# Output-projection start of the conformer layer: first weight half split on GpSimd, squares and residual placement reordered on ScalarE

A Trainium2 kernel in raw Bass, reviewed for correctness before it was run.

## The reference

~~~python
import math
import jax, jax.numpy as jnp
from jax import lax
import numpy as np
D_MODEL = 2048
BATCH = 1
SEQ = 256
DEPTH = 2
CHUNK = 64
N_A = DEPTH // 2
N_B = DEPTH - N_A
CONV_WIDTH = 31
SB_HEADS = 16
SB_HEAD_DIM = D_MODEL // SB_HEADS
Q_BLOCK = 128
PEER_HEADS = 8
N_KEYS = 128
N_EXPERTS = N_KEYS * N_KEYS
PEER_TOPK = 16
D_QUERY = 256
D_QHALF = D_QUERY // 2
TOKEN_BLOCK = 128
ALPHA = (2.0 * DEPTH) ** 0.25
DEEPNORM_BETA = (8.0 * DEPTH) ** -0.25
LN_EPS = 1e-5
kernel_name = "yoco_conformer_stickbreaking_peer"
def layer_norm(x, g, b):
    xf = x.astype(jnp.float32)
    mu = jnp.mean(xf, axis=-1, keepdims=True)
    var = jnp.mean(jnp.square(xf - mu), axis=-1, keepdims=True)
    y = (xf - mu) * lax.rsqrt(var + LN_EPS)
    return (y * g + b).astype(x.dtype)
def conformer_conv(x, w_in, b_in, w_dw, b_dw, ln_g, ln_b, w_out, b_out):
    h = x @ w_in + b_in
    a, gate = jnp.split(h, 2, axis=-1)
    h = a * jax.nn.sigmoid(gate)
    h = lax.conv_general_dilated(
        h, w_dw.astype(h.dtype), window_strides=(1,), padding=[(CONV_WIDTH - 1, 0)],
        dimension_numbers=("NWC", "WIO", "NWC"), feature_group_count=D_MODEL) + b_dw
    h = layer_norm(h, ln_g, ln_b)
    h = jax.nn.swish(h)
    return h @ w_out + b_out
def split_heads(t):
    b, s, _ = t.shape
    return t.reshape(b, s, SB_HEADS, SB_HEAD_DIM).transpose(0, 2, 1, 3)
def stick_breaking_attention(q, k, v):
    seq = q.shape[2]
    scale = SB_HEAD_DIM ** -0.5
    outs = []
    for blk in range(seq // Q_BLOCK):
        t0, t1 = blk * Q_BLOCK, (blk + 1) * Q_BLOCK
        qb = q[:, :, t0:t1]
        kb = k[:, :, :t1]
        vb = v[:, :, :t1]
        z = jnp.einsum("bhtd,bhsd->bhts", qb, kb,
                       preferred_element_type=jnp.float32) * scale
        t_idx = t0 + jnp.arange(Q_BLOCK)[:, None]
        s_idx = jnp.arange(t1)[None, :]
        mask = s_idx < t_idx
        log_one_minus = jnp.where(mask, jax.nn.log_sigmoid(-z), 0.0)
        log_rest = lax.cumsum(log_one_minus, axis=3, reverse=True) - log_one_minus
        att = jnp.where(mask, jnp.exp(jax.nn.log_sigmoid(z) + log_rest), 0.0)
        outs.append(jnp.einsum("bhts,bhsd->bhtd", att.astype(vb.dtype), vb))
    return jnp.concatenate(outs, axis=2)
def peer(x, w_q, sub_keys, u_tab, v_tab):
    b, s, d = x.shape
    n_tok = b * s
    xt = x.reshape(n_tok, d)
    q = (xt @ w_q).reshape(n_tok, PEER_HEADS, 2, D_QHALF)
    sc = jnp.einsum("thcd,hckd->thck", q, sub_keys,
                    preferred_element_type=jnp.float32)
    top_s, top_i = lax.top_k(sc, PEER_TOPK)
    cand_s = (top_s[:, :, 0, :, None] + top_s[:, :, 1, None, :]).reshape(
        n_tok, PEER_HEADS, PEER_TOPK * PEER_TOPK)
    cand_e = (top_i[:, :, 0, :, None] * N_KEYS + top_i[:, :, 1, None, :]).reshape(
        n_tok, PEER_HEADS, PEER_TOPK * PEER_TOPK)
    best_s, best_j = lax.top_k(cand_s, PEER_TOPK)
    experts = jnp.take_along_axis(cand_e, best_j, axis=-1)
    gates = jax.nn.softmax(best_s, axis=-1).astype(x.dtype)
    n_blk = n_tok // TOKEN_BLOCK
    def block_fn(args):
        xb, eb, gb = args
        u = u_tab[eb]
        h = jnp.einsum("thkd,td->thk", u, xb)
        coef = gb * jax.nn.gelu(h, approximate=False)
        return jnp.einsum("thk,thkd->td", coef, v_tab[eb])
    out = lax.map(block_fn, (xt.reshape(n_blk, TOKEN_BLOCK, d),
                             experts.reshape(n_blk, TOKEN_BLOCK, PEER_HEADS, PEER_TOPK),
                             gates.reshape(n_blk, TOKEN_BLOCK, PEER_HEADS, PEER_TOPK)))
    return out.reshape(b, s, d)
def setup_inputs(seed: int = 0) -> dict:
    key = jax.random.key(seed)
    ks = jax.random.split(key, 20)
    D = D_MODEL
    f32 = jnp.float32
    nrm = lambda k, shape, scale: jax.random.normal(k, shape, f32) * scale
    return {
        "x": jax.random.normal(ks[0], (BATCH, SEQ, D), f32),
        "conv_w_in": nrm(ks[1], (N_A, D, 2 * D), D ** -0.5),
        "conv_b_in": nrm(ks[2], (N_A, 2 * D), 0.02),
        "conv_w_dw": nrm(ks[3], (N_A, CONV_WIDTH, 1, D), CONV_WIDTH ** -0.5),
        "conv_b_dw": nrm(ks[4], (N_A, D), 0.02),
        "conv_ln_g": 1.0 + nrm(ks[5], (N_A, D), 0.02),
        "conv_ln_b": nrm(ks[6], (N_A, D), 0.02),
        "conv_w_out": nrm(ks[7], (N_A, D, D), D ** -0.5 * DEEPNORM_BETA),
        "conv_b_out": nrm(ks[8], (N_A, D), 0.02),
        "attn_w_kv": jnp.concatenate([
            nrm(ks[9], (D, D), D ** -0.5),
            nrm(ks[10], (D, D), D ** -0.5 * DEEPNORM_BETA)], axis=1),
        "attn_w_q": nrm(ks[11], (N_B, D, D), D ** -0.5),
        "attn_w_o": nrm(ks[12], (N_B, D, D), D ** -0.5 * DEEPNORM_BETA),
        "peer_w_q": nrm(ks[13], (DEPTH, D, PEER_HEADS * D_QUERY), D ** -0.5),
        "peer_sub_keys": nrm(ks[14], (DEPTH, PEER_HEADS, 2, N_KEYS, D_QHALF), D_QHALF ** -0.5),
        "peer_u": nrm(ks[15], (DEPTH, N_EXPERTS, D), D ** -0.5),
        "peer_v": nrm(ks[16], (DEPTH, N_EXPERTS, D), DEEPNORM_BETA),
        "ln_g": 1.0 + nrm(ks[17], (DEPTH, 2, D), 0.02),
        "ln_b": nrm(ks[18], (DEPTH, 2, D), 0.02),
    }
def reference(x, conv_w_in, conv_b_in, conv_w_dw, conv_b_dw, conv_ln_g, conv_ln_b,
              conv_w_out, conv_b_out, attn_w_kv, attn_w_q, attn_w_o,
              peer_w_q, peer_sub_keys, peer_u, peer_v, ln_g, ln_b):
    k_shared = None
    v_shared = None
    for i in range(DEPTH):
        if i < N_A:
            y = conformer_conv(x, conv_w_in[i], conv_b_in[i], conv_w_dw[i], conv_b_dw[i],
                               conv_ln_g[i], conv_ln_b[i], conv_w_out[i], conv_b_out[i])
        else:
            j = i - N_A
            q = split_heads(x @ attn_w_q[j])
            o = stick_breaking_attention(q, k_shared, v_shared)
            b, _, s, _ = o.shape
            y = o.transpose(0, 2, 1, 3).reshape(b, s, D_MODEL) @ attn_w_o[j]
        x = layer_norm(ALPHA * x + y, ln_g[i, 0], ln_b[i, 0])
        x = layer_norm(ALPHA * x + peer(x, peer_w_q[i], peer_sub_keys[i], peer_u[i], peer_v[i]),
                       ln_g[i, 1], ln_b[i, 1])
        if i == N_A - 1:
            kv = x @ attn_w_kv
            k_part, v_part = jnp.split(kv, 2, axis=-1)
            k_shared = split_heads(k_part)
            v_shared = split_heads(v_part)
    return x
_drawn_inputs = setup_inputs
def setup_inputs(seed=0):
    import zlib
    import numpy as np
    out = dict(_drawn_inputs(seed))
    spreads = {}
    factors = {}
    for name, (base, spread) in spreads.items():
        noise = np.random.default_rng([zlib.crc32(name.encode()), seed]).standard_normal(out[name].shape)
        drawn = base * np.exp(spread * noise) if base else spread * noise
        out[name] = __import__('jax').numpy.asarray(drawn.astype(out[name].dtype))
    for name, factor in factors.items():
        out[name] = (out[name] * factor).astype(out[name].dtype)
    return out
~~~

## The kernel before

This version passed the check below.

Parts that the change does not touch are left out, as marked.

~~~python
from contextlib import ExitStack
import concourse.bass as bass
from concourse import mybir
F32 = mybir.dt.float32
F32R = mybir.dt.float32r
U32 = mybir.dt.uint32
F8 = mybir.dt.float8e4
ALU = mybir.AluOpType
ACT = mybir.ActivationFunctionType
AX_X = mybir.AxisListType.X
P = 128
LN_EPS = 1e-5
TOPK = 16
RING = 4
U_RING = 8
TURNED = (0, 4)
G_RING = 6
D_RING = 4
BATCH = 4
SETS = 4
PAIR = 2
FIRST_ADDS = 32
OPEN_GATHERS = 48
LAST = 12
DOUBLE = 2
EARLY = 8
PLACED = 7
ROOMS = 4
LN_STEPS = 13
LN_HEAD = 9
ROUTING = (("keys", 0, 0, 1), ("pairs", 0, 0, 1), ("keys", 0, 1, 2), ("pairs", 0, 1, 2), ("part", 0, 0, 2),
# ... lines 32 to 36 left out
PART_STEPS = 16
PAIR_ROWS = 4
PAIR_COLS = 4
PAIRS = PAIR_ROWS * TOPK + (TOPK - PAIR_ROWS) * PAIR_COLS
PILOT = 4
PE_TAPS = 3
LAST_TAPS = 10
PAIRED = 12
CH_GROUPS = ((0, 1), (1, 4), (4, 8), (8, 12), (12, 16))
def build(nc, x, conv_w_in, conv_b_in, conv_w_dw, conv_b_dw, conv_ln_g, conv_ln_b, conv_w_out, conv_b_out,
          attn_w_kv, attn_w_q, attn_w_o, peer_w_q, peer_sub_keys, peer_u, peer_v, ln_g, ln_b, out):
    _, S, D = x.shape
    KC = D // P
    TB = S // P
    W = conv_w_dw.shape[1]
    PAD = W - 1
    HEADS = D // P
    LAYERS, PH, _, NKEY, DQ = peer_sub_keys.shape
    HC = PH * 2
    NEXP = peer_u.shape[1]
    SLOTS = PH * TOPK
    GROUPS = SLOTS // U_RING
    RING_GROUPS = TB * GROUPS - 1
# ... lines 60 to 65 left out
    DOTTED = [s for s in range(U_RING) if s not in TURNED]
    NT, ND = len(TURNED), len(DOTTED)
    HALF = D // 2
    TILES = TB * SLOTS
    ADDS = TILES - LAST // TB
    BATCHES = P // BATCH
    ROUNDS = P // (SETS * PAIR)
    LOOP_ADDS = (TILES - LAST) // (2 * G_RING) * 2 * G_RING
    V_COPIES = (LOOP_ADDS - OPEN_GATHERS) // G_RING
    ALPHA = (2.0 * LAYERS) ** 0.25
    SCALE = float(P) ** -0.5
# ... lines 77 to 83 left out
    ROUTE_STEPS = sum(route_steps(r[0], r[3] - r[2]) for r in ROUTING)
    Q = D // 512
    PANELS = 8
    assert TB == 2 and KC == 16 and Q == 4 and NKEY == P and DQ == P and HC == KC and EARLY == U_RING
    P_OUT, P_WQ = 2 * PANELS, [3 * PANELS, 8 * PANELS]
    P_K, P_V, P_Q, P_O = 4 * PANELS, 5 * PANELS, 6 * PANELS, 7 * PANELS
    HALVES = 2 * PANELS
    DVE_TAPS = W - PE_TAPS
    CHUNK_STEPS = DVE_TAPS + 2
    def first_half(n):
        return 2 * (n - P_OUT)
    IN_HALVES = 2 * P_OUT
    U_OUT, U_WQ = first_half(P_OUT), [first_half(n) for n in P_WQ]
    U_K, U_V, U_Q, U_O = first_half(P_K), first_half(P_V), first_half(P_Q), first_half(P_O)
    TOKEN_MAJOR = (range(U_OUT, U_OUT + HALVES), range(U_V, U_V + HALVES), range(U_O, U_O + HALVES))
    with ExitStack() as ctx:
        def sb(name, shape, dt=F32):
            return ctx.enter_context(nc.sbuf_tensor(name, shape, dt))
        def sem(name):
            return ctx.enter_context(nc.semaphore(name))
        ps = ctx.enter_context(nc.psum_tensor("ps", [P, 8, 512], F32))
# ... lines 105 to 119 left out
        NB_IN = 2 * KC
# ... lines 121 to 201 left out
        AW = S + P
# ... lines 203 to 276 left out
        def landed(n):
            return (n - P_OUT) // 2 + 1
        def raw_half(u):
            slot, m = (u // 2) % 2, u % 2
            if any(u in r for r in TOKEN_MAJOR):
                return panel_tok(slot)[:, m, :]
            return panel_chan(slot)[:, :, m * P:(m + 1) * P]
        def half_as(buf, u):
            v = buf[:, u % 2, :]
            return v if any(u in r for r in TOKEN_MAJOR) else v.rearrange("p (c n) -> p c n", c=KC)
        def buffer_free(u):
            return IN_HALVES + u - 1
        def chunk_taps(c):
# ... lines 290 to 358 left out
        def _(sp):
# ... lines 360 to 381 left out
            RT = W * KC // 4
# ... lines 383 to 389 left out
            def load_split(w, n, p, token_major=False, col=0):
# ... lines 391 to 393 left out
                elif n >= P_K + 2 or n < P_K:
                    sp.wait_ge(w_split, 2 * (local - 1))
                if token_major:
                    to, src = panel_tok(local % 2), by_columns(w)[:, 2 * p:2 * p + 2, col:col + D]
# ... lines 398 to 406 left out
            def load_v(layer):
# ... lines 408 to 410 left out
                for k in range(D_RING):
                    sp.wait_ge(set_weighed, act_weighed(layer, (k + 1) * (ROUNDS // D_RING)))
                    sp.wait_ge(set_weighed_pool, pool_weighed(layer, (k + 1) * (ROUNDS // D_RING)))
                    sp.wait_ge(d_used, layer * NKEY + k + 1)
                    sp.dma_start(all_v[:, k, :], rows[k * P:(k + 1) * P, HALF:D]).then_inc(v_all[k], 16)
                with sp.Fori(1, full) as i:
                    for k in range(D_RING):
                        sp.wait_ge(d_used, i * D_RING + (layer * NKEY + k + 1))
                        sp.dma_start(all_v[:, k, :], rows[bass.ds(i * (D_RING * P) + k * P, P), HALF:D]).then_inc(v_all[k], 16)
                sp.wait_ge(mix_taken, 2 + BATCHES * TB * (layer + 1))
                for k in range(D_RING):
                    if k == 2:
                        sp.wait_ge(d_used, D_RING + layer * NKEY + 2 * HALF // P)
                    row = full * D_RING + k
                    sp.dma_start(last_row(k), rows[row * P:(row + 1) * P, HALF:D]).then_inc(v_last[k], 16)
                sp.wait_ge(d_used, D_RING + layer * NKEY + full * D_RING)
                load_rows(2 * layer + 1)
# ... lines 428 to 444 left out
            for tb in range(TB):
                for half in range(2):
                    sp.wait_ge(ln_steps[3], row_done(3, tb, 2 * half + 1))
                    cols = slice(half * (D // 2), (half + 1) * (D // 2))
                    sp.dma_start(out[0, tb * P:(tb + 1) * P, cols], x_tok[:, tb, cols]).then_inc(stored, 16)
            sp.wait_ge(stored, 16 * TB * 2)
        @block.gpsimd
        def _(pool):
# ... lines 453 to 465 left out
            pool.tensor_scalar(alpha_ident[:, :], ident[:, :], ALPHA, None, ALU.mult).then_inc(consts, 1)
            def split_half(u):
                pool.wait_ge(w_rounded, u + 1)
                pool.wait_ge(proj, buffer_free(u))
                whole = u in TOKEN_MAJOR[0]
                for q in range(Q):
                    part = slice(q * 512, (q + 1) * 512) if whole else (slice(None), slice(q * Q, (q + 1) * Q))
                    last = pool.tensor_tensor(out=half_as(w_lo, u)[:, part] if whole else half_as(w_lo, u)[:, part[1], :],
                                              in0=raw_half(u)[:, part] if whole else raw_half(u)[:, part[1], :],
                                              in1=(half_as(w_hi, u)[:, part] if whole else half_as(w_hi, u)[:, part[1], :]).bitcast(F32),
                                              op=ALU.subtract)
                last.then_inc(w_split, 1)
            def add_pair(n):
                pool.wait_ge(squared, n + 1)
                if n > 1:
                    pool.wait_ge(paired_sum, n - 1)
                pool.tensor_tensor(out=paired, in0=conv_pair[:, :, 0, :] if n == 1 else paired,
                                   in1=conv_pair[:, :, n, :], op=ALU.add).then_inc(paired_sum, 1)
            for u in range(IN_HALVES):
                pool.wait_ge(in_rounded, u + 1)
                if u >= 2:
                    pool.wait_ge(proj, u - 1)
                for q in range(Q):
                    ks = slice(q * Q, (q + 1) * Q)
                    last = pool.tensor_tensor(out=in_half(w_lo, u)[:, ks, :], in0=in_raw(u)[:, ks, :],
                                              in1=in_half(w_hi, u)[:, ks, :].bitcast(F32), op=ALU.subtract)
                last.then_inc(in_split, 1)
                if u % 2 and u // 2 > KC // 2 + 2:
                    add_pair(u // 2 - KC // 2 - 2)
            for n in range(KC // 2 - 2, PAIRED):
                add_pair(n)
            def shift_rows(n):
                pool.wait_ge(rows_loaded, 32 * (n + 1))
                for q in range(Q):
                    cols = slice(q * 512, (q + 1) * 512)
                    pool.wait_ge(row_scaled, shared_row_done(n, q))
                    pool.tensor_tensor(out=x_tok[:, 0, cols], in0=x_tok[:, 0, cols], in1=ln_rows[:, 1, cols],
                                       op=ALU.add).then_inc(row_shifted, 1)
            for layer in range(LAYERS):
                pool.wait_ge(w_split, U_WQ[layer])
                shift_rows(2 * layer)
                def copy_numbers(half, tb, slots, copies):
                    pool.tensor_copy(index_now[:, half, :], index[:, tb, slots]).then_inc(index_copied, 1)
                    pool.wait_ge(index_copied, copies)
                    pool.sem_inc(pool_tick, 1)
                def issue(tile, half, s, landed_in):
                    pool.indirect_dma_start(
                        tile, None, u_tab, bass.IndirectOffsetOnAxis(ap=index_now[:, half, s:s + 1], axis=0)).then_inc(landed_in, 16)
                def gather_tile(half, s, turns, uses):
                    if s in TURNED:
                        pool.wait_ge(u_turned, turns + (2 * TURNED.index(s) + 2))
                    else:
                        pool.wait_ge(u_used, uses + (DOTTED.index(s) + 1))
                    pool.sem_inc(pool_tick, 1)
                    issue(u_tile(s), half, s, u_row[s])
                def gather_group(tb, group, half, i=None):
                    n = ring_group(layer, tb) + group
                    copies = layer * (RING_GROUPS - 1 + V_COPIES) + tb * GROUPS + group - 1
                    slot = group * U_RING
                    if i is None:
                        copy_numbers(half, tb, slice(slot, slot + U_RING), copies)
                    else:
# ... lines 528 to 542 left out
                def next_half(u):
                    pool.wait_ge(w_split, U_WQ[layer] + u)
                    split_half(U_WQ[layer] + u)
                for u in range(8):
# ... lines 547 to 554 left out
                gather_early(7, EARLY)
                pool.wait_ge(w_split, U_WQ[layer] + HALVES - 2)
                gather_first(0, 2)
                next_half(HALVES - 1)
                pool.wait_ge(w_split, U_WQ[layer] + HALVES)
                gather_first(2, 4)
                pool.wait_ge(proj, 2 * (P_WQ[layer] + PANELS))
                gather_first(4, U_RING)
                for group in (2, 3):
# ... lines 564 to 619 left out
                if layer == 0:
                    pool.wait_ge(d_used, D_RING + NKEY)
                    pool.wait_ge(w_split, U_K)
                    for u in range(2):
                        split_half(U_K + u)
        @block.tensor
        def _(pe):
# ... lines 627 to 630 left out
            def turn_x(n):
                for tb in range(TB):
                    if n == 0:
                        pe.wait_ge(x_loaded[tb], 16)
                    for j in range(KC // 4):
# ... lines 636 to 642 left out
                        mm.then_inc(xt_ready, 1)
            def passes(k, u, hi, lo, cols, x_cols):
                for w, xx in ((w_hi, hi), (w_hi, lo), (w_lo, hi)):
                    yield half_as(w, u)[:, k, cols] if cols is not None else half_as(w, u), xx[:, k, x_cols]
            def multiply_chan(u, j):
                for k in range(KC):
                    for t, (w, xx) in enumerate(passes(k, u, x_hi, x_lo, slice(0, P), slice(0, S))):
                        mm = pe.matmul(ps[:, j, 0:S], w, xx, start=(k == 0 and t == 0), stop=(k == KC - 1 and t == 2))
                mm.then_inc(proj, 1)
            def multiply_chan_by_pass(i, u, n):
                pe.wait_ge(x_split, 8 * (n - 1) + 1)
                for k in range(KC):
                    if k % 4 == 0:
                        pe.wait_ge(xt_taken, 8 * n + Q + k // 4 + 1)
                    pe.matmul(ps[:, 0, 0:S], half_as(w_hi, u)[:, k, :], x_hi[:, k, :], start=(k == 0), stop=False)
                pe.wait_ge(w_split, i * 8 + (u + 1))
                for k in range(KC):
                    pe.matmul(ps[:, 0, 0:S], half_as(w_lo, u)[:, k, :], x_hi[:, k, :], start=False, stop=False)
                for k in range(KC):
                    if k % 4 == 0:
                        pe.wait_ge(x_split, 8 * (n - 1) + Q + k // 4 + 1)
                    mm = pe.matmul(ps[:, 0, 0:S], half_as(w_hi, u)[:, k, :], x_lo[:, k, :], start=False, stop=(k == KC - 1))
                mm.then_inc(proj, 1)
            def split_chan(u0, taken0, n):
                with pe.Fori(0, HALVES // 8) as i:
                    for j in range(8):
                        pe.wait_ge(w_split if j else w_rounded, i * 8 + (u0 + j + 1))
                        pe.wait_ge(chunk_taken, i * 8 + (taken0 + j + 1))
                        if j:
# ... lines 672 to 674 left out
            def split_tok(u0, hi, lo, ready, add, bank_free=None, taken=(), low_last=False):
# ... lines 676 to 688 left out
                def multiply_low_last(k, tb):
                    products = list(passes(k, u0 + k, hi, lo, None, slice(tb * P, (tb + 1) * P)))
                    for t, (w, xx) in enumerate(products):
                        if t == 2 and tb == 0:
                            pe.wait_ge(w_split, u0 + k + 1)
                        for q in range(Q):
                            mm = pe.matmul(ps[:, Q * tb + q, :], xx, w[:, q * 512:(q + 1) * 512], start=False, stop=False,
                                           skip_group_check=True)
                    return mm
                def finish_high_first(k):
                    products = list(passes(k, u0 + k, hi, lo, None, slice(0, P)))
                    pe.wait_ge(w_rounded, u0 + k + 1)
                    for w, xx in products[0:2]:
                        for q in range(Q):
                            pe.matmul(ps[:, q, :], xx, w[:, q * 512:(q + 1) * 512], start=False, stop=False, skip_group_check=True)
                    pe.wait_ge(w_split, u0 + k + 1)
                    w, xx = products[2]
                    for q in range(Q):
# ... lines 707 to 710 left out
                for k in range(KC):
                    if low_last and k < KC - 2:
                        pe.wait_ge(w_rounded, u0 + k + 1)
                        ready(k)
                        multiply_low_last(k, 0)
                        multiply_low_last(k, 1).then_inc(proj, 1)
                        continue
                    if k == KC - 1:
# ... lines 719 to 772 left out
            for c in range(KC):
# ... lines 774 to 780 left out
                if c == 0:
# ... lines 782 to 784 left out
                    RT = W * KC // 4
# ... lines 786 to 1003 left out
            def first_query():
                pe.wait_ge(w_rounded, U_Q + 1)
                for n, xx in enumerate((x_hi, x_lo)):
                    for k in range(KC):
                        pe.matmul(ps[:, 6, 0:S], half_as(w_hi, U_Q)[:, k, :], xx[:, k, :], start=(n == 0 and k == 0), stop=False)
                pe.wait_ge(w_split, U_Q + 1)
                for k in range(KC):
                    mm = pe.matmul(ps[:, 6, 0:S], half_as(w_lo, U_Q)[:, k, :], x_hi[:, k, :], start=False, stop=(k == KC - 1))
                mm.then_inc(proj, 1)
            def open_o(k, bank):
                pe.wait_ge(w_split, U_O + k + 1)
                tb, q = bank // Q, bank % Q
                for w, xx in passes(k, U_O + k, o_hi, o_lo, None, slice(tb * P, (tb + 1) * P)):
                    pe.matmul(ps[:, bank, :], xx, w[:, q * 512:(q + 1) * 512], start=False, stop=False, skip_group_check=True)
            for t in range(-2, HEADS + 3):
                if t + 2 < HEADS:
# ... lines 1020 to 1023 left out
                    else:
                        pe.wait_ge(w_split, U_Q + h + 1)
                        if h >= 2:
                            pe.wait_ge(chunk_taken, 8 + 32 + h - 1)
# ... lines 1028 to 1082 left out
        def _(act):
# ... lines 1084 to 1099 left out
            def scale_rows(n):
                act.wait_ge(ln_steps[n], norm_at(n, 0) + LN_HEAD)
                for q in range(Q):
                    act.activation(x_tok[:, 0, q * 512:(q + 1) * 512], ps[:, q, :], ACT.Copy,
                                   scale=lnv[:, 0, 2:3]).then_inc(row_scaled, 1)
            def round_half(u, whole_half_used=True):
                if u % 2 == 0:
                    n = P_OUT + u // 2
                    act.wait_ge(panel[n % 2], 16 * landed(n))
                if whole_half_used:
                    act.wait_ge(proj, buffer_free(u))
                act.activation(half_as(w_hi, u), raw_half(u), ACT.Copy).then_inc(w_rounded, 1)
            def exp_of(layer, tb):
                act.wait_ge(route[layer], route_at("logits", tb, 0) + 1)
# ... lines 1114 to 1116 left out
            def round_in(u):
                act.wait_ge(in_panel[u % 4], 16 * (u // 4 + 1))
                if u >= 2:
                    act.wait_ge(in_hi_used, u - 1)
                    act.wait_ge(in_split, u - 1)
                act.activation(in_half(w_hi, u), in_raw(u), ACT.Copy).then_inc(in_rounded, 1)
            def gate_of(c):
                act.wait_ge(proj, 2 * c + 2)
                act.wait_ge(glu_done, c + 3)
                act.activation(sig[:, c % 2, :], ps[:, c % 4, S:2 * S], ACT.Sigmoid, bias=vec[:, KC + c:KC + c + 1]).then_inc(sig_ready, 1)
            def make_diagonals(c):
                if c == KC - 1:
                    act.wait_ge(in_hi_used, IN_HALVES)
                elif c >= 2:
                    act.wait_ge(part_sum, c - 1)
                for n in range(chunk_taps(c)):
                    at = (W - chunk_taps(c) + n) * KC + c
                    last = act.activation(diagonal(c, n), ident[:, :], ACT.Copy, scale=taps[:, at:at + 1])
                last.then_inc(diag_made, 1)
            def square(k, count):
                act.wait_ge(shifted, k + count)
                act.activation(squares[:, k:k + count, :], conv[:, k:k + count, :], ACT.Square).then_inc(squared, count)
            def place_residual(tb, q):
                act.wait_ge(x_biased, 2 * TB)
                act.wait_ge(bank_claimed, Q * tb + q + 1)
                act.activation(ps[:, Q * tb + q, :], x_tok[:, tb, q * 512:(q + 1) * 512], ACT.Copy).then_inc(res_placed, 1)
            for u in range(2):
                round_in(u)
            for c in range(KC):
                if c < KC - 1:
                    round_in(2 * c + 2)
                if c == 0:
                    act.wait_ge(vec_t, 1)
                    act.activation(vec[:, :], ps[:, 6, 0:NB_IN + 3 * KC], ACT.Copy).then_inc(vec_taken, 1)
                    act.wait_ge(vec_t, 2)
                    act.activation(taps[:, :], ps[:, 7, 0:W * KC], ACT.Copy).then_inc(vec_taken, 1)
                    act.wait_ge(vec_taken, 2)
                gate_of(c)
                make_diagonals(c)
                if c < KC - 1:
                    round_in(2 * c + 3)
                if c in (KC // 2 + 2, KC // 2 + 3):
                    square(4 * (c - KC // 2 - 2), 4)
                if c > KC // 2 + 3:
                    square(c - 4, 1)
            square(KC - 4, 1)
            for q in range(3):
                place_residual(0, q)
            square(KC - 3, 1)
            for u in range(2):
                round_half(U_OUT + u)
            place_residual(0, 3)
            square(KC - 2, 1)
            place_residual(1, 0)
            square(KC - 1, 1)
            place_residual(1, 1)
            act.preload_act_table(ACT.Sqrt)
            act.wait_ge(ch_steps, 4)
            act.activation(ch_rstd[:, 1, :], ch_rstd[:, 0, :], ACT.Sqrt).then_inc(ch_act, 1)
            act.preload_act_table(ACT.Silu)
            def swish(k):
                act.wait_ge(ch_steps, divided(k))
                act.activation(conv[:, k, :], conv[:, k, :], ACT.Silu, scale=vec[:, NB_IN + KC + k:NB_IN + KC + k + 1],
                               bias=vec[:, NB_IN + 2 * KC + k:NB_IN + 2 * KC + k + 1]).then_inc(ch_act, 1)
                act.wait_ge(ch_act, 2 * k + 2)
                act.activation(x_hi[:, k, :], conv[:, k, :], ACT.Copy).then_inc(ch_act, 1)
            for k in range(4):
                swish(k)
            for u in range(2, HALVES):
                round_half(U_OUT + u)
                if u + 2 < KC:
                    swish(u + 2)
            def peer(layer):
                norm(2 * layer, 0)
                scale_rows(2 * layer)
                norm(2 * layer, 1)
                round_half(U_WQ[layer])
                take_x(1 + 2 * layer, 0)
                take_x(1 + 2 * layer, 1)
                round_half(U_WQ[layer] + 1)
                def take_keys():
                    for j in range(4):
                        act.wait_ge(sk_ready, 4 * layer + j + 1)
                        act.activation(sk_t[:, 4 * j:4 * j + 4, :], ps[:, Q + j, :].rearrange("p (a b) -> p a b", a=4),
                                       ACT.Copy).then_inc(sk_taken, 1)
                def take_scores(h):
                    for m in range(2 * h, 2 * h + 2):
                        act.wait_ge(score_ready, HC * layer + m + 1)
                        act.activation(scores_of(m),
                                       ps[:, query_bank(m), S:2 * S].rearrange("p (t k) -> p t k", t=TB), ACT.Copy).then_inc(score_taken, 1)
                def round_query_half(m):
                    act.wait_ge(w_hi_used, HALVES * layer + m - 1)
                    act.wait_ge(w_split, U_WQ[layer] + m - 1)
                    round_half(U_WQ[layer] + m, False)
                for m in range(HALVES):
                    if m and m % 2 == 0:
                        take_scores(m // 2 - 1)
                    if m + 2 < HALVES:
                        round_query_half(m + 2)
                    act.wait_ge(proj, 2 * P_WQ[layer] + m + 1)
                    if m >= 8:
                        act.wait_ge(score_ready, HC * layer + m - 7)
# ... lines 1219 to 1327 left out
                take_round(ROUNDS - 1, 1)
                act.wait_ge(d_used, D_RING + layer * NKEY + (2 * HALF + LAST // TB * P) // P)
                for j in range(LAST // TB):
                    _, slot = add_of(TILES - LAST // TB + j)
# ... lines 1332 to 1345 left out
            for u in range(U_K + 2, U_Q + 2):
# ... lines 1347 to 1349 left out
                if u == U_Q + 1:
                    act.wait_ge(proj, 2 * P_Q)
                    take_v((6, 7))
                round_half(u)
                c = u - 2
                if c < U_V:
                    act.wait_ge(proj, IN_HALVES + c + 1)
                    act.activation(k_t[:, c - U_K, :], ps[:, c % 8, 0:S], ACT.Copy).then_inc(chunk_taken, 1)
                elif c == U_Q - 1:
                    take_v((4, 5))
            act.preload_act_table_set("natural_log_exp_and_others")
            for t in range(-1, HEADS + 3):
                if t + 3 < HEADS + 2:
                    round_half(U_Q + t + 3)
                if t + 1 < HEADS:
                    h = t + 1
                    act.wait_ge(proj, IN_HALVES + U_Q + h + 1)
                    act.activation(q_t[:, h, :], ps[:, 6 + h % 2, 0:S], ACT.Copy, scale=SCALE).then_inc(chunk_taken, 1)
                if 0 <= t - 2 < HEADS:
# ... lines 1369 to 1391 left out
        def _(dve):
# ... lines 1393 to 1397 left out
            for tb in range(TB):
                for j in range(Q):
# ... lines 1400 to 1402 left out
                    dve.tensor_tensor(out=x_lo[part], in0=ps[:, b, :].rearrange("p (a b) -> p a b", a=4),
                                      in1=x_hi[part].bitcast(F32), op=ALU.subtract).then_inc(in_x_split, 1)
            dve.wait_ge(bias_loaded, 16)
            dve.wait_ge(xt_ready, KC // 4 * TB)
            for tb in range(TB):
                for c in range(2):
                    cols = slice(c * HALF, (c + 1) * HALF)
                    dve.scalar_tensor_tensor(out=x_tok[:, tb, cols], in0=x_tok[:, tb, cols], scalar=ALPHA,
                                             in1=bias_row[:, cols], op0=ALU.mult, op1=ALU.add).then_inc(x_biased, 1)
            dve.wait_ge(vec_taken, 2)
            def tap(w, c):
                return taps[:, w * KC + c:w * KC + c + 1]
            def convolve(c):
# ... lines 1416 to 1433 left out
                else:
                    dve.scalar_tensor_tensor(out=sums[1], in0=pad[:, 1:1 + S], scalar=tap(1, c), in1=pilot,
                                             op0=ALU.mult, op1=ALU.subtract).then_inc(conv_steps, 1)
                for w in range(2, own):
                    dve.wait_ge(conv_steps, at + w - 1)
                    to = part_run if w == own - 2 else sums[w % 2]
                    dve.scalar_tensor_tensor(out=to, in0=pad[:, w:w + S], scalar=tap(w, c), in1=sums[w % 2],
                                             op0=ALU.mult, op1=ALU.add).then_inc(conv_steps, 1)
                dve.wait_ge(conv_steps, at + own)
                dve.scalar_tensor_tensor(out=part_run, in0=sums[(own - 1) % 2], scalar=vec[:, NB_IN + c:NB_IN + c + 1], in1=part_run,
                                         op0=ALU.add, op1=ALU.add).then_inc(conv_steps, 1)
                dve.wait_ge(conv_steps, at + own + 1)
                dve.wait_ge(part_sum, c + 1)
                return dve.tensor_tensor(out=conv[:, c, :], in0=part_run, in1=ps[:, Q + e, 0:S], op=ALU.add)
            for c in range(KC // 2):
                convolve(c).then_inc(conv_steps, 1)
            dve.wait_ge(ch_stat, 1)
            dve.tensor_copy(pilot, ps[:, 7, 0:S]).then_inc(ch_steps, 1)
            dve.wait_ge(ch_steps, 1)
            dve.wait_ge(conv_steps, tap_at(KC // 2))
            for q in range(2):
                c = conv[:, 4 * q:4 * q + 4, :]
                dve.tensor_tensor(out=c, in0=c, in1=pilot.unsqueeze(1).to_broadcast([P, 4, S]), op=ALU.subtract).then_inc(shifted, 4)
            for c in range(KC // 2, KC):
                convolve(c).then_inc(shifted, 1)
            def split_half(u):
                dve.wait_ge(w_rounded, u + 1)
                dve.wait_ge(proj, buffer_free(u))
                dve.tensor_tensor(out=half_as(w_lo, u), in0=raw_half(u), in1=half_as(w_hi, u).bitcast(F32),
                                  op=ALU.subtract).then_inc(w_split, 1)
            def split_part(u, c):
                cols = slice(c * HALF, (c + 1) * HALF)
                return dve.tensor_tensor(out=half_as(w_lo, u)[:, cols], in0=raw_half(u)[:, cols],
                                         in1=half_as(w_hi, u)[:, cols].bitcast(F32), op=ALU.subtract)
            dve.wait_ge(w_rounded, U_OUT + 1)
            dve.wait_ge(proj, buffer_free(U_OUT))
            split_part(U_OUT, 0)
            dve.wait_ge(ch_stat, 2)
            dve.tensor_copy(ch_mean, ps[:, 7, 0:S]).then_inc(ch_steps, 1)
            dve.wait_ge(ch_steps, 2)
            dve.tensor_tensor(out=ch_msq, in0=ch_mean, in1=ch_mean, op=ALU.mult).then_inc(ch_steps, 1)
            dve.wait_ge(ch_steps, 3)
            dve.wait_ge(ch_stat, 3)
            dve.scalar_tensor_tensor(out=ch_rstd[:, 0, :], in0=ps[:, 7, S:2 * S], scalar=LN_EPS, in1=ch_msq,
                                     op0=ALU.add, op1=ALU.subtract).then_inc(ch_steps, 1)
            def centre(g):
                first, last = CH_GROUPS[g]
                c = conv[:, first:last, :]
                dve.tensor_tensor(out=c, in0=c, in1=ch_mean.unsqueeze(1).to_broadcast([P, last - first, S]), op=ALU.subtract).then_inc(ch_steps, 1)
            def divide(g):
                first, last = CH_GROUPS[g]
                dve.wait_ge(ch_steps, divided(first) - 1)
                c = conv[:, first:last, :]
                dve.tensor_tensor(out=c, in0=c, in1=ch_rstd[:, 0:1, :].to_broadcast([P, last - first, S]), op=ALU.mult).then_inc(ch_steps, 1)
            dve.wait_ge(shifted, KC)
            dve.wait_ge(squared, KC)
            centre(0)
            dve.wait_ge(ch_act, 1)
            dve.reciprocal(ch_rstd[:, 0, :], ch_rstd[:, 1, :]).then_inc(ch_steps, 1)
            divide(0)
            def conv_low(k):
                dve.wait_ge(ch_act, 2 * k + 3)
                dve.tensor_tensor(out=conv_lo[:, k, :], in0=conv[:, k, :], in1=x_hi[:, k, :].bitcast(F32),
                                  op=ALU.subtract).then_inc(conv_split, 1)
            centre(1)
            conv_low(0)
            split_part(U_OUT, 1).then_inc(w_split, 1)
            divide(1)
            split_half(U_OUT + 1)
            conv_low(1)
            centre(2)
            divide(2)
            for k in range(2, 4):
                conv_low(k)
            split_half(U_OUT + 2)
            centre(3)
            divide(3)
            split_half(U_OUT + 3)
            conv_low(4)
            centre(4)
            divide(4)
            split_half(U_OUT + 4)
            conv_low(5)
            for u in range(5, HALVES):
                split_half(U_OUT + u)
                if u + 1 < KC:
                    conv_low(u + 1)
            def norm(n, tb, wait_bank):
                taken = early_banks(n)
                at = norm_at(n, tb) - taken
                for q in range(Q - taken):
                    wait_bank(q)
                    dve.bn_stats(stats[:, tb, q, :], ps[:, Q * tb + q, :]).then_inc(ln_steps[n], 1)
                if taken:
                    dve.wait_ge(dense_stats, (n // 2) * TB * taken + (tb + 1) * taken)
                dve.wait_ge(ln_steps[n], at + 4)
                dve.bn_aggr(mv[:, tb, :], stats[:, tb, :, :]).then_inc(ln_steps[n], 1)
# ... lines 1531 to 1533 left out
                for c in range(2):
                    cols = slice(c * HALF, (c + 1) * HALF)
                    of = ps[:, Q * tb + 2 * c:Q * tb + 2 * c + 2, :].rearrange("p a b -> p (a b)")
                    dve.scalar_tensor_tensor(out=of, in0=of, scalar=mv[:, tb, 0:1], in1=ln_rows[:, 0, cols],
                                             op0=ALU.subtract, op1=ALU.mult).then_inc(ln_steps[n], 1)
                dve.wait_ge(ln_act[n], tb + 1)
                dve.reciprocal(lnv[:, tb, 2:3], lnv[:, tb, 1:2]).then_inc(ln_steps[n], 1)
# ... lines 1541 to 1543 left out
                for q in range(Q):
                    cols = slice(q * 512, (q + 1) * 512)
                    dve.scalar_tensor_tensor(out=x_tok[:, tb, cols], in0=ps[:, Q * tb + q, :], scalar=lnv[:, tb, 2:3],
                                             in1=ln_rows[:, 1, cols], op0=ALU.mult, op1=ALU.add).then_inc(ln_steps[n], 1)
            def top16(values, indices, table, rows, at, done):
                for r in range(rows):
# ... lines 1550 to 1567 left out
            def route_pairs(layer, tb, first, last):
# ... lines 1569 to 1573 left out
                for part, rows, cols in ((slice(0, whole), slice(0, PAIR_ROWS), TOPK), (slice(whole, PAIRS), slice(PAIR_ROWS, TOPK), PAIR_COLS)):
                    shape = [P, n, rows.stop - rows.start, cols]
                    dve.tensor_tensor(out=pair_s[:, 0:n, part].rearrange("p t (a b) -> p t a b", b=cols),
                                      in0=keys[:, :, 0, rows].unsqueeze(3).to_broadcast(shape),
                                      in1=keys[:, :, 1, 0:cols].unsqueeze(2).to_broadcast(shape), op=ALU.add).then_inc(done, 1)
                dve.wait_ge(done, at + 2)
                top16(lambda r: best_s[:, tb, first + r, :], lambda r: best_j[:, tb, first + r, :], lambda r: pair_s[:, r, :], n, at + 2, done)
            def part_numbers(layer, tb, first, last):
# ... lines 1582 to 1597 left out
                dve.wait_ge(done, at + 6)
                dve.tensor_tensor(out=row_f[:, 1, slots], in0=flat_j, in1=row_f[:, 1, slots], op=ALU.subtract).then_inc(done, 1)
                dve.wait_ge(done, at + 7)
            def part_key(layer, tb, first, last, c):
# ... lines 1602 to 1625 left out
            def gate_logits(layer, tb):
                best = best_s[:, tb, :, :]
                dve.tensor_tensor(out=logits[:, :, :], in0=best, in1=best[:, :, 0:1].to_broadcast([P, PH, TOPK]),
                                  op=ALU.subtract).then_inc(route[layer], 1)
            def gates(layer, tb):
                done = route[layer]
# ... lines 1632 to 1639 left out
            def x_low(n, tb):
                for j in range(Q):
# ... lines 1642 to 1644 left out
                    dve.tensor_tensor(out=x_lo[part], in0=ps[:, b, :].rearrange("p (a b) -> p a b", a=4),
                                      in1=x_hi[part].bitcast(F32), op=ALU.subtract).then_inc(x_split, 1)
            def peer(layer):
                def sublayer_sum(tb, q):
# ... lines 1649 to 1652 left out
                    else:
                        dve.wait_ge(proj, 2 * P_WQ[layer])
                def mixer_sum(tb, q):
                    if q == 0 and tb == 0:
# ... lines 1657 to 1917 left out
_INS = ["x", "conv_w_in", "conv_b_in", "conv_w_dw", "conv_b_dw", "conv_ln_g", "conv_ln_b", "conv_w_out", "conv_b_out",
        "attn_w_kv", "attn_w_q", "attn_w_o", "peer_w_q", "peer_sub_keys", "peer_u", "peer_v", "ln_g", "ln_b"]
def kernel(**inputs):
# ... lines 1921 to 1925 left out
    for name in _INS:
        a = np.ascontiguousarray(inputs[name])
        arrays[f"in_{name}"] = a
        args.append(nc.dram_tensor(f"in_{name}", a.shape, mybir.dt.from_np(a.dtype), kind="ExternalInput").ap())
    out = nc.dram_tensor("out_dram", inputs["x"].shape, F32, kind="ExternalOutput").ap()
# ... lines 1931 to 1934 left out
~~~

## The change

The change shortens the stretch between the last convolution chunks and the first output-projection matmuls. The low part of the first `conv_w_out` half moves from VectorE, where it was done in two pieces around the channel statistics, to GpSimd, which is idle after its last `add_pair`. ScalarE squares convolved chunks 9 to 12 one chunk earlier. It places the residuals of banks 4 and 5 only after the Sqrt, so the statistics that gate layer norm are ready sooner.

~~~diff
--- before.py
+++ after.py
@@ -493,8 +493,9 @@
                 if u % 2 and u // 2 > KC // 2 + 2:
                     add_pair(u // 2 - KC // 2 - 2)
             for n in range(KC // 2 - 2, PAIRED):
                 add_pair(n)
+            split_half(U_OUT)
             def shift_rows(n):
                 pool.wait_ge(rows_loaded, 32 * (n + 1))
                 for q in range(Q):
                     cols = slice(q * 512, (q + 1) * 512)
@@ -1150,30 +1151,33 @@
                     act.activation(vec[:, :], ps[:, 6, 0:NB_IN + 3 * KC], ACT.Copy).then_inc(vec_taken, 1)
                     act.wait_ge(vec_t, 2)
                     act.activation(taps[:, :], ps[:, 7, 0:W * KC], ACT.Copy).then_inc(vec_taken, 1)
                     act.wait_ge(vec_taken, 2)
+                if c == KC - 1:
+                    square(KC - 4, 1)
                 gate_of(c)
                 make_diagonals(c)
                 if c < KC - 1:
                     round_in(2 * c + 3)
                 if c in (KC // 2 + 2, KC // 2 + 3):
                     square(4 * (c - KC // 2 - 2), 4)
-                if c > KC // 2 + 3:
+                if c == KC // 2 + 4:
                     square(c - 4, 1)
-            square(KC - 4, 1)
+                if KC // 2 + 4 <= c < KC - 1:
+                    square(c - 3, 1)
+            square(KC - 3, 1)
+            square(KC - 2, 1)
             for q in range(3):
                 place_residual(0, q)
-            square(KC - 3, 1)
-            for u in range(2):
-                round_half(U_OUT + u)
+            round_half(U_OUT)
             place_residual(0, 3)
-            square(KC - 2, 1)
-            place_residual(1, 0)
+            round_half(U_OUT + 1)
             square(KC - 1, 1)
-            place_residual(1, 1)
             act.preload_act_table(ACT.Sqrt)
             act.wait_ge(ch_steps, 4)
             act.activation(ch_rstd[:, 1, :], ch_rstd[:, 0, :], ACT.Sqrt).then_inc(ch_act, 1)
+            place_residual(1, 0)
+            place_residual(1, 1)
             act.preload_act_table(ACT.Silu)
             def swish(k):
                 act.wait_ge(ch_steps, divided(k))
                 act.activation(conv[:, k, :], conv[:, k, :], ACT.Silu, scale=vec[:, NB_IN + KC + k:NB_IN + KC + k + 1],
@@ -1460,15 +1464,8 @@
                 dve.wait_ge(w_rounded, u + 1)
                 dve.wait_ge(proj, buffer_free(u))
                 dve.tensor_tensor(out=half_as(w_lo, u), in0=raw_half(u), in1=half_as(w_hi, u).bitcast(F32),
                                   op=ALU.subtract).then_inc(w_split, 1)
-            def split_part(u, c):
-                cols = slice(c * HALF, (c + 1) * HALF)
-                return dve.tensor_tensor(out=half_as(w_lo, u)[:, cols], in0=raw_half(u)[:, cols],
-                                         in1=half_as(w_hi, u)[:, cols].bitcast(F32), op=ALU.subtract)
-            dve.wait_ge(w_rounded, U_OUT + 1)
-            dve.wait_ge(proj, buffer_free(U_OUT))
-            split_part(U_OUT, 0)
             dve.wait_ge(ch_stat, 2)
             dve.tensor_copy(ch_mean, ps[:, 7, 0:S]).then_inc(ch_steps, 1)
             dve.wait_ge(ch_steps, 2)
             dve.tensor_tensor(out=ch_msq, in0=ch_mean, in1=ch_mean, op=ALU.mult).then_inc(ch_steps, 1)
@@ -1496,9 +1493,8 @@
                 dve.tensor_tensor(out=conv_lo[:, k, :], in0=conv[:, k, :], in1=x_hi[:, k, :].bitcast(F32),
                                   op=ALU.subtract).then_inc(conv_split, 1)
             centre(1)
             conv_low(0)
-            split_part(U_OUT, 1).then_inc(w_split, 1)
             divide(1)
             split_half(U_OUT + 1)
             conv_low(1)
             centre(2)
~~~

## The check

The check is the build for the chip, then a run in the instruction-level simulator with its race detector on. The run must end, and the outputs must be finite and agree with the reference within bounds. The ways it can end:

A. it passes
B. a data race: two accesses to the same memory (SBUF, PSUM or DRAM) that nothing orders, a PSUM bank conflict among them
C. a semaphore race: a wait that different increments can meet, or an increment or clear that is not ordered with a wait and can change what the wait sees
D. deadlock or hang: instructions wait on each other for ever, whether the build finds the cycle, the simulator stops, or the run times out
E. NaN or inf turns up in an output or on the way
F. wrong values: finite, but they differ from the reference by more than the check allows
G. a read of memory that was never written or still holds another tile's data, or an access out of bounds
H. the build refuses the kernel: no space, an operand or instruction that the hardware rules do not allow, or a check of the builder such as low-precision accumulation
I. the chip stops the program with an error

## The review, before the run

**Counting of `w_split`.** `U_OUT` is 0 and `IN_HALVES` is 32. Before the change, all sixteen increments for `U_OUT` to `U_OUT + 15` came from VectorE in program order, so value n meant halves 0 to n-1 were split. Now half 0 is incremented by GpSimd (`split_half(U_OUT)` after the last `add_pair`) and halves 1 to 15 by VectorE. The total is still 16, so `pool.wait_ge(w_split, U_WQ[layer])` still holds.

**Order of those two producers.** This place deserves the least trust.
- GpSimd's split of half 0 waits for `w_rounded` >= 1 and `proj` >= 31.
- VectorE's `split_half(U_OUT + 1)` waits for `w_rounded` >= 2 and `proj` >= 32.
- Neither waits for the other's increment.

An indirect chain could still order them, so each was followed:
- VectorE has earlier waited for `ch_stat` 2 and 3, `shifted` and `squared` 16, and `ch_act` 1 and 3.
- The statistics depend on GpSimd through increments such as `in_split` and `paired_sum`, the last of them in `add_pair(11)`. That precedes the split in GpSimd's program and says nothing about the split itself.
- ScalarE's waits up to `swish(0)` are on semaphores such as `shifted`, `panel`, `proj`, `bank_claimed`, `x_biased` and `ch_steps`. None is on `w_split`.
- TensorE cannot wait for `w_split` 1 before `ch_stat` 3 or `bank_claimed` 6. The old version raised `w_split` to 1 only after both, so it would have deadlocked.

No edge is left from GpSimd's half 0 to VectorE's half 1.

**Effect on the reader.** In `multiply_low_last`, TensorE does `pe.wait_ge(w_split, u0 + k + 1)`, which is >= 1 for k = 0, and then reads `half_as(w_lo, 0)`. If GpSimd is late, VectorE's half 1 raises the count to 1 and TensorE reads `w_lo` half 0 while it is being written.

In a typical run GpSimd wins. The Trainium skill's GPSIMD Engine Reference gives about 4.5 µs for a 2048-element fp32 two-input op, and VectorE has several large passes to do first. The values would then be right, but timing is not an ordering.

Elsewhere the code guards this case: `next_half` waits for `w_split` at `U_WQ[layer] + u` before it splits, and `pool.wait_ge(w_split, U_K)` precedes the key halves. The new call hands over to VectorE with no such wait. `dve.wait_ge(w_split, U_OUT + 1)` before `split_half(U_OUT + 1)` would close it.

**Buffers of half 0: safe.** `proj` >= 31 frees `w_lo` slot 0 from input half 30. `w_rounded` >= 1 carries the landing of the raw panel. SP's reload wait at count 2 needs both increments.

**Shapes: safe.** `whole` is true for `U_OUT`, so four 512-column slices cover 2048 columns. All operands are in SBUF.

**Squares: count is right.**
- c=10 gives 0–3 and c=11 gives 4–7.
- c=12 gives 8 and 9, c=13 gives 10, c=14 gives 11.
- 12 comes before the last gate, and 13, 14 and 15 follow.
- That is sixteen increments in ascending order.

**Deadlock from earlier squares: unlikely.** `square(12)` before `gate_of(15)` needs `convolve(12)`. `make_diagonals(14)` has already waited for `part_sum` 13, and gates to 14 are done. It would jam only if `convolve(12)` needed gate 15. The GLU lines are hidden, but two `sig` slots make that improbable.

**Residuals: safe as far as shown.** The order of `res_placed` is unchanged and `bank_claimed` still guards each bank. Moving (1,0) and (1,1) behind `ch_steps` 4 would hang only if the statistics matmuls waited for those residuals, and they have no reason to.

**Activation tables: safe.** Copy after the Sqrt preload is available in every set.

**VectorE's removed waits: safe.** Its last GLU already follows `proj` 32 through `sig_ready`.

**Numerics.** The subtraction is the same, on another engine.

Chances: A 15%, B 7%, C 70%, D 4%, E 0.5%, F 1.5%, G 1%, H 0.5%, I 0.5%.

Forecast: C.

## The result

The version failed with a semaphore race.

~~~text
SemaphoreRace: PE (I-4958) waits for semaphore $159 w_split >= 1, which can be met by Pool (I-659) (incremented it to 1) and also by DVE (I-16408) (incremented it to 2): on hardware the wait may pass after either.
~~~

## The repair

A later version passed the same check. Against the failing version:

~~~diff
--- before.py
+++ after.py
@@ -1489,18 +1489,19 @@
             dve.reciprocal(ch_rstd[:, 0, :], ch_rstd[:, 1, :]).then_inc(ch_steps, 1)
             divide(0)
             def conv_low(k):
                 dve.wait_ge(ch_act, 2 * k + 3)
                 dve.tensor_tensor(out=conv_lo[:, k, :], in0=conv[:, k, :], in1=x_hi[:, k, :].bitcast(F32),
                                   op=ALU.subtract).then_inc(conv_split, 1)
             centre(1)
             conv_low(0)
             divide(1)
+            dve.wait_ge(w_split, U_OUT + 1)
             split_half(U_OUT + 1)
             conv_low(1)
             centre(2)
             divide(2)
             for k in range(2, 4):
                 conv_low(k)
             split_half(U_OUT + 2)
             centre(3)
             divide(3)
~~~

## Why

**What changed in the counting.** `U_OUT` is 0, so `w_split` counts the split halves of the output projection from 1. Before the change VectorE made all sixteen increments. Half 0 came from `split_part(U_OUT, 1).then_inc(w_split, 1)` and halves 1 to 15 from `split_half`, all in program order. A value of 1 could only mean that half 0 was split.

The change deletes both `split_part` calls and adds `split_half(U_OUT)` on GpSimd, after the last `add_pair`. Half 0 now comes from GpSimd and half 1 from VectorE's `split_half(U_OUT + 1)`.

**No edge between the two increments.** GpSimd waits for `w_rounded` >= 1 and `proj` >= 31. VectorE waits for `w_rounded` >= 2 and `proj` >= 32. Neither waits for the other. VectorE's earlier waits on `shifted`, `squared`, `ch_stat` and `ch_act` reach back to GpSimd, as far as the printed code shows, only through increments such as `in_split` and `paired_sum`, which come before its split and do not include it.

**How the message arises.** TensorE waits with `pe.wait_ge(w_split, u0 + k + 1)`, which is >= 1 for k = 0. In the simulated run GpSimd came first ("incremented it to 1") and VectorE second ("incremented it to 2"). Since nothing fixes that order, VectorE's increment could equally be the one that lifts the count to 1. The wait would then release TensorE to read `half_as(w_lo, 0)` while GpSimd is still writing it.

**The repair.** Its one line, `dve.wait_ge(w_split, U_OUT + 1)`, stands before `split_half(U_OUT + 1)`. At that point VectorE has added nothing to `w_split`, so only GpSimd's increment can satisfy it. Every VectorE increment then follows GpSimd's for half 0. A value of 1 again means half 0, and n means halves 0 to n-1.

This is a cure and not a silencing: it makes the missing edge and leaves half 0 on GpSimd. It closes no cycle. GpSimd's split needs `squared` >= 12 for its last `add_pair`, `w_rounded` 1 and `proj` 31. VectorE has by then waited for `squared` 16 and for `ch_act` 1, and ScalarE reaches that Sqrt only after `round_half(U_OUT)`. The repaired version passed the check.

The repair leaves the other edits alone: the earlier squares, the later `place_residual(1, 0)` and `place_residual(1, 1)`, and the moved `round_half` calls. They have nothing to do with this fault.

**Not settled.** The call that passes `low_last` for the output projection is left out above, so which printed TensorE wait was instruction I-4958 is inferred from its value. The run is reported only as a semaphore race, so whether any simulated value would have been wrong is not shown.

## On a chip

It could do harm: if GpSimd finished half 0 after VectorE finished half 1, TensorE could multiply by a partly written `w_lo` and give wrong values without an error. The code leaves that order open, and the Trainium skill's SBUF page says a GpSimd instruction that reads SBUF can be blocked outright by a VectorE instruction with two SBUF inputs, so GpSimd's finish can move. In the simulated run GpSimd came first, and no chip run is shown.

## The review in hindsight

The forecast was right. The deciding step was to list the waits of the two producers side by side ("Neither waits for the other's increment") and then to look for an indirect chain before concluding that none exists. It also refused to let GpSimd's likely head start count as order, and the line it proposed is the repair's line.

One line it marked safe is not: "SP's reload wait at count 2 needs both increments." Without the edge, VectorE alone can bring the count to 2, through halves 1 and 2. Half 2 needs `proj` 33, which TensorE can reach once its >= 1 wait has been met by VectorE's half 1. SP's `sp.wait_ge(w_split, 2 * (local - 1))` could then allow a reload of the raw panel that GpSimd is still reading. The review treated the count as if its order were already fixed. Carrying its own finding on to the later values of `w_split` would have shown this.

## What to carry to other kernels

When one step of a counted sequence moves to another engine, list every increment of its semaphore by engine and look for an edge between the last increment of one producer and the first of the next. A correct total does not help a wait for an intermediate value, because a later step's increment can stand in for an earlier one. Make the producer that comes second in the count wait for the value the first one leaves, as the repair does here, and re-read all waits on that semaphore and not just the first.
